# A change to a kernel

A Trainium2 kernel in raw Bass. Each change is traced through the code before it is run; then its result is given, and at the end why.

## The inputs

From the reference program:

~~~python
D_MODEL = 1024
BATCH = 1
SEQ = 128
DEPTH = 2
DEC_BATCH = 1
DEC_SEQ = 256
PAST_LEN = 128
GRID_W = 64
BRANCH_W = 512
N_BRANCH = 4
H_A = 4
DH_A = 128
MLSTM_CHUNK = 128
H_B = 8
DH_B = 64
NA_ROWS = 8
NA_COLS = 16
NA_QCB = 16
NA_KSPAN = 32
H_C = 8
KV_C = 2
DH_C = 64
SWA_WINDOW = 128
SWA_BLK = 128
H_D = 4
DH_D = 64
QBLK = 128
N_GROUPS = 4
EXP_PER_GROUP = 4
N_EXPERTS = N_GROUPS * EXP_PER_GROUP
TOP_K_INNER = 2
D_EXPERT = 256
ROPE_BASE = 10000.0
EPS = 1e-6
IN_SPLITS = (H_A * DH_A, H_A * DH_A, H_A * DH_A, H_A * DH_A, 2 * H_A, 2 * H_A,
             H_B * DH_B, H_B * DH_B, H_B * DH_B,
             H_C * DH_C, KV_C * DH_C, KV_C * DH_C,
             H_D * 2 * DH_D, H_D * 2 * DH_D, H_D * 2 * DH_D,
             N_BRANCH * D_MODEL)
N_IN = sum(IN_SPLITS)
kernel_name = 'hybrid_diffusion_trunk_step'
F32 = jnp.float32
~~~

The reference program's inputs, by name, type and shape:

~~~text
x_prompt: float32 [1, 128, 1024]
x_sample: float32 [1, 256, 1024]
cache_nat_k: float32 [1, 2, 128, 8, 64]
cache_nat_v: float32 [1, 2, 128, 8, 64]
cache_swa_k: float32 [1, 2, 128, 2, 64]
cache_swa_v: float32 [1, 2, 128, 2, 64]
cache_diff_k: float32 [1, 2, 128, 4, 128]
cache_diff_v: float32 [1, 2, 128, 4, 128]
state_mlstm_C: float32 [1, 2, 2, 4, 128, 128]
state_mlstm_n: float32 [1, 2, 2, 4, 128]
state_mlstm_m: float32 [1, 2, 2, 4]
c: float32 [1, 1024]
c_ctx: float32 [1024]
norm_mix: float32 [2, 1024]
norm_ffn: float32 [2, 1024]
norm_final: float32 [1024]
w_mod: float32 [2, 1024, 6144]
b_mod: float32 [2, 6144]
w_in: float32 [2, 1024, 10000]
mlstm_i_bias: float32 [2, 2, 4]
mlstm_f_bias: float32 [2, 2, 4]
mlstm_norm: float32 [2, 512]
nat_rpb: float32 [2, 8, 15, 31]
swa_sink: float32 [2, 8]
diff_lq1: float32 [2, 64]
diff_lk1: float32 [2, 64]
diff_lq2: float32 [2, 64]
diff_lk2: float32 [2, 64]
diff_subln: float32 [2, 128]
w_branch: float32 [2, 4, 512, 1024]
w_out: float32 [2, 1024, 1024]
router_group: float32 [2, 1024, 4]
router_expert: float32 [2, 1024, 16]
w_exp_gate: float32 [2, 16, 1024, 256]
w_exp_up: float32 [2, 16, 1024, 256]
w_exp_down: float32 [2, 16, 256, 1024]
~~~

## The kernel

This version passes the check below. Parts that the changes do not touch are left out, as marked.

~~~python
from contextlib import ExitStack
import numpy as np
import concourse.bass as bass
from concourse import mybir
F32 = mybir.dt.float32
F32R = mybir.dt.float32r
ALU = mybir.AluOpType
ACT = mybir.ActivationFunctionType
AX = mybir.AxisListType.X
P = 128
D = 1024
DEPTH = 2
T_LAT, T_CTX, PAST = 256, 128, 128
# ... lines 14 to 20 left out
KD = D // P
EPS = 1e-6
NEG = -1e30
CHUNKS = [("proj", s, 512, 4) for s in ("Aq", "Ak", "Av", "Ao", "Bq", "Bk", "Bv", "Cq")]
CHUNKS += [("proj", "Ckv", 256, 2)]
CHUNKS += [("proj", s, 512, 4) for s in ("Dq", "Dk", "Dv")]
for _n in range(4):
    for _h in range(2):
        CHUNKS += [("gate", (_n, _h), 512, 4), ("branch", (_n, _h), 512, 2)]
CHUNKS += [("wout", _h, 512, 4) for _h in range(2)]
CHUNK_NO = {c[1] if c[0] == "proj" else c[:2]: i for i, c in enumerate(CHUNKS)}
GEMM = []
for _c, (_kind, _arg, _w, _nu) in enumerate(CHUNKS):
    GEMM += [(_c, _i, _nu) for _i in range(_nu)]
NG = len(GEMM)
FIRST_UNIT = {}
for _g, (_c, _i, _nu) in enumerate(GEMM):
    if _i == 0:
        FIRST_UNIT[_c] = _g
LAST_UNIT = {c: FIRST_UNIT[c] + CHUNKS[c][3] - 1 for c in FIRST_UNIT}
GRP = 4
NT = GRP + (TILES * P - GRP) // P
UNITS = [(_e, _u) for _e in (0, 1) for _u in range(4)] + [(0, 4), (0, 5)]
UNITS += [(_e, _u) for _e in (2, 3) for _u in range(4)]
UNITS += [(_e, _u) for _e in (1, 2, 3) for _u in (4, 5)]
GATED = [UNITS.index((_e, 3)) for _e in range(GRP)]
TURN_HID = (5, 11, 15, 19)
TURN_NEXT = 18
ROW = D + GRP
UT = len(UNITS)
NMOD = 6 * KD
TYPES = "ABCD"
TP = [(ty, w, j) for ty in "ABCD" for w in "qk" for j in range(2 if (ty, w) == ("C", "k") else 4)]
# ... lines 54 to 61 stand in the diff
    after = {g: [] for g in range(-1, NG)}
    def put(g, *steps):
        after[g] += steps
    put(0, ("dma", "stateC"))
    put(4, ("mgate",))
    put(5, ("tp", "A", "q", 0), ("tp", "A", "q", 1))
    put(6, ("tp", "A", "q", 2), ("tp", "A", "q", 3), ("mcum",))
# ... lines 69 to 87 stand in the diff
            at = g + (i if i < 9 else 9 + (i - 9) // 2)
            if i >= 3:
                put(at, ("pv", first + i - 3))
            if 2 <= i < 14:
                put(at, ("pt", first + i - 2))
            if i < 12:
# ... lines 94 to 99 stand in the diff
        put(g - 3 + i // 2, ("tp", "C", "q", i))
    put(g - 1, ("tp", "C", "k", 0), ("tp", "C", "k", 1))
    g = attention(g, 12)
    put(g - 3, ("dma", "keysD"))
    put(g - 1, ("dma", "valuesD"))
    for i in range(4):
        put(g - 3 + i // 2, ("tp", "D", "q", i))
        put(g - 2 + i // 2, ("tp", "D", "k", i))
    g = attention(g, 24)
# ... lines 109 to 116 stand in the diff
            put(36 + j, ("modv", j // KD))
            put(37 + j, ("modt", j // KD))
# ... lines 119 to 127 stand in the diff
    steps += [("mod", j) for j in range(8, 16)] + [("modv", 1), ("modt", 1), ("dma", "saveX"), ("norm", 0), ("prepare",)]
    for g in range(NG):
        steps.append(("gemm", g))
        steps += after[g]
    branch3 = steps.index(("gemm", FIRST_UNIT[CHUNK_NO["branch", (3, 0)]]))
    assert d_done < NG
    late = [s for s in steps[branch3:] if s in [("to", 1, i) for i in range(4)] or s in (("hn", 1), ("hr", 1)) or
            (s[0] in ("sc", "pt", "pv") and s[1] >= 24)]
    steps = steps[:branch3] + late + [s for s in steps[branch3:] if s not in late]
    steps += [("norm", 1), ("route",)] + [("mod", j) for j in range(40, NMOD)]
    steps += [("modv", 5), ("modt", 5), ("gt", 1), ("experts",), ("end",)]
    return steps
SCHEDULE = schedule()
TP_NO = {s[1:]: i for i, s in enumerate(s for s in SCHEDULE if s[0] == "tp")}
assert set(TP_NO) == set(TP)
STREAM = [s for s in SCHEDULE if s[0] in ("mod", "gemm")]
NU = len(STREAM) + GRP * UT
RAW = 6
CONV = 3
NBLOCK = NT * UT // RAW
assert UT % RAW == 0 and len(STREAM) % RAW == 0 and NG % CONV == 0 and UT % CONV == 0
POS_OF = [p for p, s in enumerate(STREAM) if s[0] == "gemm"]
MODPOS = [p for p, s in enumerate(STREAM) if s[0] == "mod"]
PC_NMIX, PC_NFFN, PC_BMOD, PC_N = 0, KD, 2 * KD, 2 * KD + NMOD
PCOLS = PC_N + 2 * H_A
ROWS = {}
_o = 0
# ... lines 155 to 164 left out
    def at(self, layer, index):
        return self.handle, self.value(layer, index)
# ... lines 167 to 170 left out
def program(nc, a, out, counts):
    ctx = ExitStack()
    with ctx:
# ... lines 174 to 188 left out
        pA = sb("pA", [P, 4, TILES, 512])
# ... lines 190 to 201 left out
        hs = nc.alloc_sbuf_tensor_at("hs", [P, ROW], F32, offset=bhi0_at + 4 * (TILES + 1) * D)
        yo = nc.alloc_sbuf_tensor_at("yo", [P, D], F32, offset=pB_at)
        h_sorted = nc.dram_tensor("h_sorted", (NT * P, ROW), F32, kind="Internal").ap()
        y_sorted = nc.dram_tensor("y_sorted", (NT * P, D), F32, kind="Internal").ap()
# ... lines 206 to 210 left out
        sig = sb("sig", [P, TILES, 512])
        cst, nrow = sig[:, 2, :], sig[0:1, 0:2, :]
# ... lines 213 to 241 left out
        gate = sb("gate", [P, GRP])
# ... lines 243 to 254 left out
        Ckv = pC[:, :, 512:768]
        gbc = pC[:, :, :].rearrange("p t n -> p (t n)")[:, 0:2 * D].rearrange("p (c n) -> p c n", c=2)
        merged = [pA[:, 3, :, :], pB[:, 2, :, :]]
        slot = {"Aq": pA[:, 0], "Ak": pA[:, 1], "Av": pA[:, 2], "Ao": pA[:, 3], "Bq": pB[:, 0], "Bk": pB[:, 1],
                "Bv": pB[:, 2], "Cq": Cq, "Ckv": Ckv, "Dq": pA[:, 1], "Dk": pA[:, 2], "Dv": pA[:, 0]}
        zeros = sig[:, :, :].rearrange("p t n -> p (t n)")[:, 0:ROW]
        hid = sig[:, :, :].rearrange("p t n -> p (t n)")[:, 0:TILES * DEXP].rearrange("p (t n) -> p t n", t=TILES)
        gact = sig[:, :, :].rearrange("p t n -> p (t n)")[:, TILES * DEXP:].rearrange("p (t n) -> p t n", t=TILES)
# ... lines 263 to 266 left out
        S = ctx.enter_context(nc.psum_tensor("S", [P, 2, 512], F32))
# ... lines 268 to 285 left out
        tp_pe, tp_act, rope_dve = sg("tp_pe"), sg("tp_act"), sg("rope_dve")
        diag_pool, m1_pe, mmax_dve, mexp_act, ms_dve = (sg("diag_pool"), sg("m1_pe"), sg("mmax_dve"), sg("mexp_act"),
                                                        sg("ms_dve"))
        kw_pool, m2_pe, sT_act, m3_pe, mh_dve = sg("kw_pool"), sg("m2_pe"), sg("sT_act"), sg("m3_pe"), sg("mh_dve")
        mc_act, ct_dve, m_out = sg("mc_act"), sg("ct_dve"), sg("m_out", 16)
# ... lines 291 to 314 left out
        dve_ord, act_ord, pool_ord = sg("dve_ord"), sg("act_ord"), sg("pool_ord")
# ... lines 316 to 332 left out
        def evacuated(c, t):
            if CHUNKS[c][0] in ("proj", "gate"):
                return ev_act, TILES * sum(CHUNKS[i][0] in ("proj", "gate") for i in range(c)) + t
            return ev_dve, TILES * sum(CHUNKS[i][0] not in ("proj", "gate") for i in range(c)) + t
        def pooled(c, t):
            n = sum(CHUNKS[i][0] == "wout" or (CHUNKS[i][0] == "branch" and CHUNKS[i][1][0] > 0) for i in range(c))
            return TILES * n + t
        def load_bias(sp, need, l, b):
            ty, t, j = AU[BIASED[b]]
            if ty == "B":
# ... lines 343 to 349 left out
        def route(dve, need, own, tt):
# ... lines 351 to 363 left out
            gmax, m1, m2 = rw[:, :, 5:6], rw[:, :, 6:7], rw[:, :, 13:14]
# ... lines 365 to 372 left out
            first_max(eg, m1, sel1)
# ... lines 374 to 376 left out
            rt_dve.of(tt(rw[:, :, 12:13], m2, m1, ALU.subtract))
# ... lines 378 to 384 left out
            own(tt(hn[:, :, D:ROW], sel1, b4(rw[:, :, 15:16]), ALU.mult))
# ... lines 386 to 389 left out
            two, size, tiles, base, first, slot = (rw[:, 1, 60:64], rw[:, 0, 60:64], rw[:, 0, 64:68], rw[:, 0, 68:72],
# ... lines 391 to 411 left out
            own(V.tensor_reduce(slot, cum, AX, ALU.add))
            slot_dve.of(V.tensor_scalar(slot_at[:, :].unsqueeze(2), slot, -1.0, None, ALU.add))
        block = ctx.enter_context(nc.Block())
        @block.sync
        def _(sp):
            rows = a["tokens"]
            for dst, src in ((ident[:, :], a["ident"]), (tri[:, :, :], a["tri"]), (cmask[:, :, :], a["cmask"]),
                             (rope_t[:, :, :], a["rope"]), (cond[:, :, :], a["cond"]),
                             (order[:, :], a["order"]), (x[:, 0, :], rows[0]), (x[:, 1, :], rows[1]), (x[:, 2, :], rows[2])):
                sp.dma_start(dst, src).then_inc(const_in, 16)
            with sp.Fori(0, DEPTH) as l:
# ... lines 423 to 449 left out
                for s in SCHEDULE:
# ... lines 451 to 455 left out
                    elif s == ("dma", "params"):
# ... lines 457 to 461 left out
                    elif s == ("dma", "saveX"):
                        x_saved.of(sp.dma_start(a["x_scratch"].rearrange("t p n -> p t n"), x))
                    elif s == ("dma", "stateC"):
                        ct_in.of(sp.dma_start(cT[:, :, :], layer_of("state_C").rearrange("a p h n -> p (a h) n")))
                    elif s == ("dma", "outB"):
                        for w, n in (("k", "Bk"), ("v", "Bv")):
                            need(*evacuated(CHUNK_NO[n], 2))
                            kv_out["B"].of(sp.dma_start(out["nat_" + w][bass.ds(l, 1)].rearrange("a p n -> p (a n)"),
                                                        slot[n][:, 2, :]))
                    elif s == ("dma", "outC"):
                        need(*evacuated(CHUNK_NO["Ckv"], 2))
                        for w, o in (("k", 0), ("v", 128)):
                            kv_out["C"].of(sp.dma_start(out["swa_" + w][bass.ds(l, 1)].rearrange("a p n -> p (a n)"),
                                                        Ckv[:, 2, o:o + 128]))
                    elif s == ("dma", "outD"):
                        for w, n in (("k", "Dk"), ("v", "Dv")):
                            need(*evacuated(CHUNK_NO[n], 2))
                            kv_out["D"].of(sp.dma_start(out["diff_" + w][bass.ds(l, 1)].rearrange("a p n -> p (a n)"),
                                                        slot[n][:, 2, :]))
                    elif s[0] == "m3" and MU[s[1]][1] == 2:
                        d = MU[s[1]][0]
                        sp.wait_ge(*mc_act.at(l, d))
                        m_out.of(sp.dma_start(out["C"][bass.ds(l * 2 + d, 1)].rearrange("a h v k -> v (a h) k"),
                                              cst.rearrange("p (h k) -> p h k", h=H_A)))
                        m_out.of(sp.dma_start(out["n"][bass.ds(l * 2 + d, 1)], nrow[0:1, d, :]))
                        sp.wait_ge(*mh_dve.at(l, s[1]))
                        m_out.of(sp.dma_start(out["m"][bass.ds(l * 2 + d, 1)], mst[0:1, 8 + 4 * d:12 + 4 * d]))
                    elif s[0] == "dma" and s[1] in ("loadB", "keysC", "keysD"):
# ... lines 490 to 501 left out
                    elif s[0] == "dma" and s[1] in ("valuesC", "valuesD"):
# ... lines 503 to 518 left out
                    elif s == ("dma", "gate1"):
                        needs((g_out, 0), (pv_pe, 23))
                        load_gate(0)
                    elif s == ("dma", "loadX"):
                        needs((kv_out["D"], 1), (th_act, 7))
# ... lines 524 to 562 left out
            for s, n in ((kv_out["B"], 2), (kv_out["C"], 2), (kv_out["D"], 2), (m_out, 6), (x_saved, 1), (g_out, 2)):
                sp.wait_ge(s.handle, 16 * n * DEPTH)
        @block.gpsimd
        def _(pool):
            pool.memset(ones[:, :], 1.0).then_inc(start_dve, 1)
            for i, v in enumerate((-0.5, 1.0 / D, 1.0 / P, EPS, 0.5)):
# ... lines 569 to 580 left out
            with pool.Fori(0, DEPTH) as l:
# ... lines 582 to 595 left out
                def rstd(dst, src, n, width, signal):
                    own(nc.gpsimd.tensor_tensor(dst, src, cval[:, 1 if n == D else 2, 0:width], ALU.mult))
# ... lines 598 to 600 left out
                for s in SCHEDULE:
                    if s[0] == "norm":
                        pool.wait_ge(*sq_act.at(l, 3 * s[1] + 2))
                        if first:
                            pool.wait_ge(start_dve, 6)
                            first = False
                        rstd_pool.of(rstd(st[:, 0:3], st[:, 0:3], D, 3, None))
                        if s[1] == 0:
                            split(0)
                            split(1)
                        for c in range(1, KD, 2):
                            pool.wait_ge(*hf_dve.at(l, KD * s[1] + c))
                            pool.wait_ge(*hh_act.at(l, KD * s[1] + c))
                            hl_pool.of(nc.gpsimd.tensor_tensor(hlo[:, c, :], probT[:, 1, 0, :],
                                                               hhi[:, c, :].bitcast(F32), ALU.subtract))
                    elif s[0] == "gemm":
                        g = s[1]
                        if g + 2 < NG:
                            split(g + 2)
                        c, i, n = GEMM[g]
                        kind, arg = CHUNKS[c][:2]
                        if i == n - 1 and kind == "branch" and arg[0] > 0:
                            for t in range(TILES):
                                need(*evacuated(c, t))
                                ev_pool.of(nc.gpsimd.tensor_tensor(merged[arg[1]][:, t, :], merged[arg[1]][:, t, :],
                                                                   sig[:, t, :], ALU.add))
                        if i == n - 1 and kind == "wout":
                            for t in range(TILES):
# ... lines 629 to 635 stand in the diff
                        if m:
                            pool.wait_ge(*m1_pe.at(l, m - 1))
                        dv = bias[:, :, :].rearrange("p a n -> p (a n)")[:, 0:512].rearrange("p (h n) -> p h n", h=4)
                        diag_pool.of(nc.gpsimd.tensor_tensor(
                            dv, ident[:, :].unsqueeze(1).to_broadcast([P, 4, P]),
                            cc[:, t, 4 * d:4 * d + 4].unsqueeze(2).to_broadcast([P, 4, P]), ALU.mult))
                    elif s[0] == "m2" and s[1] in MUPD:
                        m = s[1]
                        d, t = MU[m]
                        pool.wait_ge(*mexp_act.at(l, m))
                        need(*evacuated(CHUNK_NO["Ak"], t))
                        if m:
                            pool.wait_ge(*m3_pe.at(l, m - 1))
                        kw_pool.of(nc.gpsimd.tensor_tensor(
                            vc[:, :].rearrange("p (h n) -> p h n", h=4),
                            slot["Ak"][:, t, :].rearrange("p (h n) -> p h n", h=4),
                            ms[:, m % 2, 24:28].unsqueeze(2).to_broadcast([P, 4, P]), ALU.mult))
                    elif s == ("dma", "loadB"):
                        pool.wait_ge(*m1_pe.at(l, len(MU) - 1))
                        wide1 = ones[:, :].unsqueeze(1).to_broadcast([P, 2, P])
                        bz_pool.of(nc.gpsimd.tensor_tensor(bias[:, :, T_LAT:], wide1, wide1, ALU.subtract))
                    elif s[0] == "hr":
                        i = s[1]
                        pool.wait_ge(*hs_dve.at(l, 3 * i + 2))
                        own(rstd(st[:, 3:15], st[:, 3:15], P, 12, None))
                        f = cval[:, 4, :] if i == 0 else row("lam", 1, 2).to_broadcast([P, 12])
                        hr_pool.of(nc.gpsimd.tensor_tensor(st[:, 3:15], st[:, 3:15], f, ALU.mult))
# ... lines 663 to 670 left out
                    elif s == ("experts",):
                        def gates(i):
                            pool.wait_ge(*q_t.in_tile(l, i, 2, 1))
                            q_gate.of(nc.gpsimd.tensor_tensor(gate[:, :], hs[:, D:ROW], ones[:, 0:GRP], ALU.mult))
# ... lines 675 to 693 left out
            nc.gpsimd.tensor_scalar(st[:, 0:3], st[:, 0:3], 1.0 / D, EPS, ALU.mult, ALU.add).then_inc(fin_rstd_pool, 1)
# ... lines 695 to 697 left out
        def _(act):
# ... lines 699 to 701 left out
            with act.Fori(0, DEPTH) as l:
# ... lines 703 to 719 left out
                for s in SCHEDULE:
                    if s[0] == "norm":
# ... lines 722 to 724 left out
                        else:
                            need(kv_out["B"], 1)
                        for t in range(TILES):
                            if w == 1:
                                act.wait_ge(*ev_pool.at(l, pooled(CHUNK_NO["wout", 1], t)))
                            sq_act.of(nc.scalar.activation(xn[:, t, :], x[:, t, :], ACT.Square,
                                                           accum_out=st[:, t:t + 1]))
                        if w == 0:
                            split(0)
                            split(1)
                        def back(c):
                            act.wait_ge(*nb_pe.at(l, c))
                            nb_act.of(nc.scalar.activation(hn[:, :, c * P:(c + 1) * P], S[:, c % 2, 0:384]
                                                            .rearrange("p (t n) -> p t n", t=TILES), ACT.Copy))
                        act.wait_ge(*rstd_pool.at(l, w))
                        xn_act.of(nc.scalar.activation(xn[:, 1, :], x[:, 1, :], ACT.Copy, scale=st[:, 1:2]))
                        for c in range(KD):
                            act.wait_ge(*hf_dve.at(l, KD * w + c))
                            hh_act.of(nc.scalar.activation(hhi[:, c, :], probT[:, c % 2, 0, :], ACT.Copy))
                            if w and c:
                                back(c - 1)
                        if w:
                            back(KD - 1)
                    elif s[0] == "gemm":
                        g = s[1]
                        if g + 2 < NG:
                            split(g + 2)
                        c, i, n = GEMM[g]
                        kind, arg = CHUNKS[c][:2]
                        if i == n - 1 and kind in ("proj", "gate"):
                            for t in range(TILES):
# ... lines 756 to 762 stand in the diff
                                            act.wait_ge(*ev_pool.at(l, pooled(cb, t)))
                                        else:
                                            need(*evacuated(cb, t))
                                    ev_act.of(nc.scalar.activation(sig[:, t, :], G[:, t, :], ACT.Tanh, scale=0.5))
                                else:
                                    w = CHUNKS[c][2]
                                    if arg == "Aq" and t == 0:
                                        act.wait_ge(*x_saved.at(l, 0))
                                    if t == 0 and arg == "Dq":
                                        act.wait_ge(*m3_pe.at(l, 3))
                                    if t == 0 and arg == "Dk":
                                        act.wait_ge(*m3_pe.at(l, 5))
                                    if t == 0 and arg == "Dv":
                                        act.wait_ge(*to_pe.at(l, 3))
                                    ev_act.of(nc.scalar.activation(
                                        slot[arg][:, t, :], G[:, t, 0:w], ACT.Copy,
                                        scale=DH_A ** -0.5 if arg == "Ak" else 1.0))
                    elif s == ("prepare",):
                        act.wait_ge(*par_in.at(l, 2))
                        smh_act.of(nc.scalar.activation(smhi[:, :, :], small[:, :, :], ACT.Copy))
                        act.wait_ge(*lam_dve.at(l, 0))
                        lam_act.of(nc.scalar.activation(lam[:, 2:4], lam[:, 0:2], ACT.Exp))
                    elif s[0] == "modv":
                        g = s[1]
                        act.wait_ge(*mod_pe.at(l, KD * g + KD - 1))
                        if g:
                            act.wait_ge(*modt_pe.at(l, g - 1))
                        if g == 2:
                            act.wait_ge(*tp_pe.at(l, TP_NO["C", "k", 1]))
# ... lines 792 to 797 left out
                    elif s[0] == "tp":
                        ty, w, j = s[1:]
                        i = TP_NO[ty, w, j]
                        act.wait_ge(*tp_pe.at(l, i))
# ... lines 802 to 806 left out
                    elif s[0] == "m1":
# ... lines 808 to 819 left out
                    elif s[0] == "m3" and MU[s[1]][1] == 2:
                        m = s[1]
                        d = MU[m][0]
                        act.wait_ge(*m3_pe.at(l, m))
                        if d:
                            act.wait_ge(*m_out.at(l, 2))
                        else:
                            act.wait_ge(zero_out, 16 * NT)
                        nc.scalar.activation(nrow[0:1, d, :], S[0:1, 0, :], ACT.Copy)
                        mc_act.of(nc.scalar.activation(cst, T[:, 0, :], ACT.Copy))
                    elif s[0] == "sc":
                        u = s[1]
                        ty, t, j = AU[u]
                        act.wait_ge(*nm_dve.at(l, u))
                        w = 384 if t < 2 else 128
                        for m in range(2):
                            src = prob[:, u % 2, m, 0:w] if u in BIASED else S[:, m, 0:w]
                            e = nc.scalar.activation(prob[:, u % 2, m, 0:w], src, ACT.Exp,
                                                     bias=am[:, u % 2, m:m + 1], accum_out=am[:, u % 2, 2 + m:3 + m])
                        if ty == "C":
                            e = nc.scalar.activation(am[:, u % 2, 6:8], am[:, u % 2, 4:6], ACT.Exp)
                        ex_act.of(e)
                    elif s[0] == "pt":
                        u = s[1]
                        w = 384 if AU[u][1] < 2 else 128
                        act.wait_ge(*pt_pe.at(l, u))
                        pa_act.of(nc.scalar.activation(probT[:, u % 2, 0, 0:w], T[:, 0, 0:w], ACT.Copy))
                    elif s[0] == "pv":
                        u = s[1]
                        ty, t, j = AU[u]
                        act.wait_ge(*pv_pe.at(l, u))
                        if ty == "D":
                            yd_act.of(nc.scalar.activation(slot["Dq"][:, t, j * P:(j + 1) * P], O[:, 0:P], ACT.Copy))
                        else:
# ... lines 854 to 859 stand in the diff
                        tanh_act.of(nc.scalar.activation(slot["Ao"], slot["Ao"], ACT.Tanh, scale=0.5))
                    elif s[0] == "to":
                        i, j = s[1:]
                        act.wait_ge(*to_pe.at(l, 4 * i + j))
                        if (i, j) == (1, 0):
                            need(*unit_done(LAST_UNIT[CHUNK_NO["branch", (0, 1)]]))
                        th_act.of(nc.scalar.activation(bhi[0][:, j, :], T[:, j % 2, 0:384], ACT.Copy))
                    elif s[0] == "gt":
                        act.wait_ge(*gt_pe.at(l, s[1]))
                        if s[1]:
                            act.wait_ge(*g_out.at(l, 0))
                        gr_act.of(nc.scalar.activation(grow[:, :], T[0:16, 1, 0:P], ACT.Copy))
                    elif s[0] == "mt":
                        c = s[1]
                        act.wait_ge(*mt_pe.at(l, c))
                        mh_act.of(nc.scalar.activation(hhi[:, c, :], T[:, c % 2, 0:384], ACT.Copy, scale=0.5))
                    elif s == ("route",):
                        small_out(1, 20)
                        act.wait_ge(*rt_dve.at(l, 0))
                        rt_act.of(nc.scalar.activation(rw[:, :, 0:5], rw[:, :, 8:13], ACT.Exp))
                    elif s == ("experts",):
                        def high(i, n):
                            p = len(STREAM) + n
                            w = w_in[p % RAW]
                            act.wait_ge(w.handle, w.value(l, p // RAW) + i * (16 * (UT // RAW)))
                            act.wait_ge(*e_unit.in_tile(l, i, UT, n - CONV))
                            hi_done.of(nc.scalar.activation(whi[:, n % CONV, :], raw[:, n % RAW, :], ACT.Copy))
# ... lines 887 to 927 left out
        def _(pe):
# ... lines 929 to 932 left out
            with pe.Fori(0, DEPTH) as l:
# ... lines 934 to 952 left out
                for s in SCHEDULE:
# ... lines 954 to 998 left out
                    elif s[0] == "gemm":
# ... lines 1000 to 1004 left out
                        if i == 0 and kind == "branch":
                            need(*((tl_dve, 3), (ol_dve, 11), (ol_dve, 23), (tl_dve, 7))[arg[0]])
                        for t in range(TILES):
                            if i == 0 and c > 0:
                                need(*evacuated(c - 1, t))
                            for k in range(ku):
                                kk = i * ku + k
                                if kind == "branch":
# ... lines 1013 to 1015 left out
                                if kind == "wout" and arg == 0 and t == 0:
# ... lines 1017 to 1061 left out
                    elif s[0] == "tp":
                        ty, w, j = s[1:]
                        i = TP_NO[ty, w, j]
                        if ty in "AB":
                            need(*evacuated(CHUNK_NO[ty + w], 2))
                            src = slot[ty + w]
                        else:
                            if ty == "C":
                                need(rope_dve, 4)
                                if w == "q":
                                    need(*evacuated(CHUNK_NO["Cq"], 2))
                            else:
                                need(rope_dve, 8)
                                need(*evacuated(CHUNK_NO["D" + w], 2))
                            src = slot[ty + w] if (ty, w) != ("C", "k") else None
# ... lines 1077 to 1081 left out
                        tp_pe.of(mm)
                        read[f"T{i % 2}"] = (tp_act, i)
                    elif s[0] == "m1":
                        m = s[1]
                        d, t = MU[m]
# ... lines 1087 to 1096 left out
                    elif s[0] == "m2":
                        m = s[1]
                        d, t = MU[m]
# ... lines 1100 to 1102 left out
                        if t < 2:
# ... lines 1104 to 1106 left out
                            else:
                                need(ct_dve, MU.index((d, 1 - t)))
# ... lines 1109 to 1118 left out
                    elif s[0] == "m3":
                        m = s[1]
                        d, t = MU[m]
                        sT = probT[:, m % 2].rearrange("p a n -> p (a n)")
                        need(sT_act, m)
                        need(*evacuated(CHUNK_NO["Av"], t))
# ... lines 1125 to 1127 left out
                        for h in range(4):
                            v = slot["Av"][:, t, h * P:(h + 1) * P]
# ... lines 1130 to 1142 left out
                        read["T1"] = read["O"] = read["S0"] = (mh_dve, m)
# ... lines 1144 to 1149 left out
                    elif s[0] == "sc":
                        u = s[1]
                        ty, t, j = AU[u]
                        kj = j // 2 if ty == "C" else j
                        i = "BCD".index(ty)
                        need(tp_act, max(TP_NO[ty, "q", j], TP_NO[ty, "k", kj]))
# ... lines 1156 to 1168 left out
                    elif s[0] == "pt":
# ... lines 1170 to 1172 left out
                        maps = 1 if ty == "D" else 2
# ... lines 1174 to 1182 left out
                    elif s[0] == "pv":
# ... lines 1184 to 1186 left out
                        if ty != "D":
# ... lines 1188 to 1192 left out
                        def values(b, lo, n):
                            if b is None:
                                return vc[:, lo:lo + n]
                            return {"B": slot["Bv"], "C": Ckv[:, :, 128:256], "D": slot["Dv"]}[ty][:, b, lo:lo + n]
                        for m in range(1 if ty == "D" else 2):
                            for i, b in enumerate(blocks):
                                pr = probT[:, u % 2, m, i * P:(i + 1) * P]
                                fl = dict(start=(i == 0), stop=(i == len(blocks) - 1))
                                if ty == "D":
                                    mm = nc.tensor.matmul(O[:, 0:P], pr, values(b, j * P, P), **fl)
                                else:
                                    lo = 64 * (2 * j + m if ty == "B" else j // 2)
                                    mm = nc.tensor.matmul(O[64 * m:64 * m + 64, 0:P], values(b, lo, 64), pr, **fl)
                        pv_pe.of(mm)
                        read["O"] = (yd_act, u - 24) if ty == "D" else (ol_dve, u)
                    elif s[0] == "to":
# ... lines 1209 to 1211 left out
                        for t in range(TILES):
                            mm = nc.tensor.transpose(T[:, j % 2, t * P:(t + 1) * P],
                                                     slot["AD"[i] + "q"][:, t, j * P:(j + 1) * P], ident[:, :])
# ... lines 1215 to 1222 left out
                    elif s[0] == "mt":
                        c = s[1]
                        b = CHUNK_NO["branch", (3, c // 4)]
# ... lines 1226 to 1232 left out
                    elif s == ("experts",):
# ... lines 1234 to 1284 left out
                        need(*evacuated(CHUNK_NO["wout", 1], 2))
# ... lines 1286 to 1290 left out
        def _(dve):
# ... lines 1292 to 1302 left out
            with dve.Fori(0, DEPTH) as l:
# ... lines 1304 to 1318 left out
                for s in SCHEDULE:
# ... lines 1320 to 1366 left out
                    elif s[0] == "gemm":
# ... lines 1368 to 1370 left out
                        if i == n - 1 and kind == "branch":
                            for t in range(TILES):
                                dve.wait_ge(*tile_pe.at(l, TILES * c + t))
                                need(*evacuated(c - 1, t))
                                dst = merged[arg[1]][:, t, :] if arg[0] == 0 else sig[:, t, :]
                                if arg == (0, 0):
                                    dve.wait_ge(*to_pe.at(l, 3))
                                if arg == (0, 1):
                                    dve.wait_ge(*pv_pe.at(l, 11))
                                    need(kv_out["B"], 1)
                                ev_dve.of(V.scalar_tensor_tensor(dst, sig[:, t, :], 1.0, G[:, t, :], ALU.add, ALU.mult))
                        if i == n - 1 and kind == "wout":
                            dve.wait_ge(*g_in.at(l, 1))
                            for t in range(TILES):
                                dve.wait_ge(*tile_pe.at(l, TILES * c + t))
                                if arg == 0:
                                    dve.wait_ge(*x_in.at(l, 0))
                                    dve.wait_ge(*ev_pool.at(l, pooled(CHUNK_NO["branch", (3, 1)], t)))
                                else:
                                    dve.wait_ge(*ev_pool.at(l, pooled(c - 1, t)))
                                ev_dve.of(tt(sig[:, t, :], G[:, t, :], gbc[:, t // 2, arg * 512:(arg + 1) * 512], ALU.mult))
                    elif s == ("mgate",):
                        dve.wait_ge(*mg_pe.at(l, 0))
                        g3 = O[:, 0:48].rearrange("p (t n) -> p t n", t=TILES)
                        own(tt(gi[:, :, :], g3[:, :, 0:8], row("ib").unsqueeze(1).to_broadcast([P, TILES, 8]), ALU.add),
                            tt(gf[:, :, :], g3[:, :, 8:16], row("fb").unsqueeze(1).to_broadcast([P, TILES, 8]), ALU.add))
                        mg_dve.of(V.scalar_tensor_tensor(ga[:, :, :], gf[:, :, :], -1.0, gf[:, :, :], ALU.mult, ALU.min))
                        dve.wait_ge(*ln_act.at(l, 0))
                        lf_dve.of(V.scalar_tensor_tensor(lf[:, :, :], gf[:, :, :], 0.0, ga[:, :, :], ALU.min, ALU.subtract))
                    elif s == ("mcum",):
                        dve.wait_ge(*mb_pe.at(l, 0))
                        own(V.tensor_copy(bt[:, :, :], O[:, 64:112].rearrange("p (t n) -> p t n", t=TILES)))
                        cc_dve.of(tt(cc[:, :, :], gi[:, :, :], bt[:, :, 0:8], ALU.subtract))
                    elif s[0] == "rope":
                        ty, w, t = s[1:]
# ... lines 1406 to 1412 stand in the diff
                        src = slot[ch][:, t, 0:64 * nh]
                        if t == 2:
                            for cp in range(2):
# ... lines 1416 to 1423 stand in the diff
                        sn = rope_t[:, t, 64:96].rearrange("p (f n) -> p f n", f=2).unsqueeze(1).to_broadcast([P, nh, 2, 16])
                        own(tt(r1.rearrange("p (h n) -> p h n", h=nh), src.rearrange("p (h n) -> p h n", h=nh),
                               rope_t[:, t, 0:64].unsqueeze(1).to_broadcast([P, nh, 64]), ALU.mult),
                            tt(u5[:, :, :, 0, :], s5[:, :, :, 1, :], sn, ALU.mult),
                            tt(u5[:, :, :, 1, :], s5[:, :, :, 0, :], sn, ALU.mult))
                        r15 = r1.rearrange(pr, h=nh, f=2, c=2)
                        for cp in range(2 if ch == "Ckv" else 1):
                            if ch == "Ckv":
                                dst = kdup[:, t, :, cp, :].rearrange("p h (f c n) -> p h f c n", f=2, c=2)
                            else:
                                dst = s5
                            a1 = tt(dst[:, :, :, 0, :], r15[:, :, :, 0, :], u5[:, :, :, 0, :], ALU.subtract)
                            dve_ord.of(a1)
                            chain[0] += 1
                            a2 = tt(dst[:, :, :, 1, :], r15[:, :, :, 1, :], u5[:, :, :, 1, :], ALU.add)
                            if cp == 1:
                                rope_dve.of(a2)
                            elif ch != "Ckv":
                                rope_dve.of(a2)
                    elif s[0] == "m1":
                        m = s[1]
                        d, t = MU[m]
                        q = ms[:, m % 2]
                        W = prob[:, m % 2].rearrange("p a n -> p (a n)")[:, 0:512]
                        m0 = mst[:, 4 * d:4 * d + 4] if t < 2 else zst[:, :]
                        b = bt[:, t, 4 * d:4 * d + 4]
                        tot = bt[:, t, 8 + 4 * d:12 + 4 * d]
# ... lines 1451 to 1466 left out
                    elif s[0] == "m3":
                        m = s[1]
                        d, t = MU[m]
                        q = ms[:, m % 2]
                        W = prob[:, m % 2].rearrange("p a n -> p (a n)")[:, 0:512]
                        ya = slot["Aq"][:, t, :]
# ... lines 1473 to 1484 left out
                        if m in (0, 1, 2):
                            mh_dve.of(tt(heads(ya), heads(num), wide(q[:, 52:56]), ALU.mult))
                        else:
                            own(tt(heads(W), heads(num), wide(q[:, 52:56]), ALU.mult))
                            mh_dve.of(tt(ya, ya, W, ALU.add))
# ... lines 1490 to 1495 left out
                    elif s[0] == "sc":
# ... lines 1497 to 1509 left out
                        if ty == "C":
# ... lines 1511 to 1517 left out
                        if ty == "C":
                            own(tt(q[:, 2:4], q[:, 2:4], q[:, 6:8], ALU.add))
                        own(V.reciprocal(q[:, 10:12], q[:, 2:4]))
                        if ty == "D":
                            own(V.tensor_scalar(prob[:, u % 2, 0, 0:w], prob[:, u % 2, 0, 0:w], q[:, 10:11], None, ALU.mult),
                                V.tensor_scalar(q[:, 11:12], q[:, 11:12], lam[:, 5:6], None, ALU.mult))
                            pn_dve.of(V.scalar_tensor_tensor(prob[:, u % 2, 0, 0:w], prob[:, u % 2, 1, 0:w], q[:, 11:12],
                                                             prob[:, u % 2, 0, 0:w], ALU.mult, ALU.add))
                        else:
                            for m in range(2):
                                ins = V.tensor_scalar(prob[:, u % 2, m, 0:w], prob[:, u % 2, m, 0:w], q[:, 10 + m:11 + m],
                                                      None, ALU.mult)
                            pn_dve.of(ins)
                    elif s[0] == "pt" and AU[s[1]][0] != "D":
                        u = s[1]
                        w = 384 if AU[u][1] < 2 else 128
                        dve.wait_ge(*pt_pe.at(l, u))
                        pb_dve.of(V.tensor_copy(probT[:, u % 2, 1, 0:w], T[:, 1, 0:w]))
                    elif s[0] == "pv" and AU[s[1]][0] != "D":
                        u = s[1]
                        ty, t, j = AU[u]
                        n = TYPES.index(ty)
                        dve.wait_ge(*oh_act.at(l, u))
                        blk = (slice(None), j, slice(t * P, (t + 1) * P))
                        ol_dve.of(tt(blo[n][blk], O[:, 0:P], bhi[n][blk].bitcast(F32), ALU.subtract))
                    elif s[0] == "hn":
                        i = s[1]
                        y = slot["AD"[i] + "q"]
                        if i == 1:
                            dve.wait_ge(*yd_act.at(l, 11))
                        for t in range(TILES):
                            own(tt(prob[:, t % 2].rearrange("p a n -> p (a n)")[:, 0:512], y[:, t, :], y[:, t, :], ALU.mult))
                            hs_dve.of(V.tensor_reduce(st[:, 3 + 4 * t:7 + 4 * t],
                                                      heads(prob[:, t % 2].rearrange("p a n -> p (a n)")[:, 0:512]), AX,
                                                      ALU.add))
                    elif s[0] == "hr":
                        i = s[1]
                        y = slot["AD"[i] + "q"]
                        dve.wait_ge(*hr_pool.at(l, i))
                        if i == 0:
                            dve.wait_ge(*tanh_act.at(l, 0))
                        for t in range(TILES):
                            if i == 0:
                                o = slot["Ao"][:, t, :]
                                own(tt(heads(y[:, t, :]), heads(y[:, t, :]), wide(st[:, 3 + 4 * t:7 + 4 * t]), ALU.mult),
                                    V.scalar_tensor_tensor(o, o, 1.0, row("anorm"), ALU.add, ALU.mult))
                                hn_dve.of(tt(y[:, t, :], y[:, t, :], o, ALU.mult))
                            else:
                                own(tt(heads(y[:, t, :]), heads(y[:, t, :]), wide(st[:, 3 + 4 * t:7 + 4 * t]), ALU.mult))
                                hn_dve.of(tt(heads(y[:, t, :]), heads(y[:, t, :]),
                                             row("subln").unsqueeze(1).to_broadcast([P, 4, P]), ALU.mult))
                    elif s[0] == "to":
                        i, j = s[1:]
                        dve.wait_ge(*th_act.at(l, 4 * i + j))
                        tl_dve.of(tt(blo[0][:, j, :], T[:, j % 2, 0:384], bhi[0][:, j, :].bitcast(F32), ALU.subtract))
                    elif s[0] == "mt":
                        c = s[1]
                        dve.wait_ge(*mh_act.at(l, c))
                        ml_dve.of(V.scalar_tensor_tensor(hlo[:, c, :], T[:, c % 2, 0:384], 0.5, hhi[:, c, :].bitcast(F32),
                                                         ALU.mult, ALU.subtract))
                    elif s == ("route",):
                        route(dve, need, own, tt)
                    elif s == ("experts",):
# ... lines 1581 to 1590 left out
                        def one_tile(i, last):
                            def hidden(e):
# ... lines 1593 to 1598 left out
                                e_hid.of(V.scalar_tensor_tensor(hid[:, e % 2, :], ga_, gate[:, e:e + 1], b[:, DEXP:],
# ... lines 1600 to 1622 left out
                    elif s == ("end",):
                        dve.wait_ge(*g_in.at(l, 3))
                        dve.wait_ge(*m_out.at(l, 5))
# ... lines 1626 to 1638 left out
def _constants():
# ... lines 1640 to 1648 left out
    rope = np.concatenate([np.stack([cos, cos], 2).reshape(T_LAT, 64), sin.reshape(T_LAT, 32)], 1)
    rope = rope.reshape(2, P, 96).transpose(1, 0, 2).astype(f)
    k = np.arange(T_LAT)
    window = np.where(np.abs(k[None, :] - k[:, None]) <= 128, 0, NEG).reshape(2, P, T_LAT).astype(f)
    return {"ident": np.eye(P, dtype=f), "tri": tri, "cmask": cmask, "rope": rope, "swa_mask": window,
# ... lines 1654 to 1663 left out
def _stream(i):
    units = np.empty((DEPTH, NU, P, 1024), np.float32)
    o = {}
    at = 0
    for name, n in (("Aq", 512), ("Ak", 512), ("Av", 512), ("Ao", 512), ("gates", 16), ("Bq", 512), ("Bk", 512), ("Bv", 512),
                    ("Cq", 512), ("Ckv", 256), ("Dq", 512), ("Dk", 512), ("Dv", 512), ("gt", 4 * D)):
        o[name] = at
        at += n
    def put(dst, w, k, cols):
        n = cols.stop - cols.start
        for j, kk in enumerate(k):
            dst[:, :, j * n:(j + 1) * n] = w[:, kk * P:(kk + 1) * P, cols]
    for p, (what, g) in enumerate(STREAM):
# ... lines 1677 to 1686 left out
        elif kind == "gate":
            lo = o["gt"] + arg[0] * D + arg[1] * 512
            put(dst, i["w_in"], k, slice(lo, lo + 512))
        elif kind == "branch":
# ... lines 1691 to 1705 left out
def _layout(i):
# ... lines 1707 to 1735 left out
    arrays = {
        "units": stream, "tokens": np.concatenate([i["x_sample"][0].reshape(2, P, D), i["x_prompt"][0].reshape(1, P, D)]),
# ... lines 1738 to 1742 left out
_OUTS = {"tokens": (TILES, P, D), "nat_k": (DEPTH, P, 512), "nat_v": (DEPTH, P, 512), "swa_k": (DEPTH, P, 128),
         "swa_v": (DEPTH, P, 128), "diff_k": (DEPTH, P, 512), "diff_v": (DEPTH, P, 512),
         "C": (DEPTH * 2, H_A, DH_A, DH_A), "n": (DEPTH * 2, 512), "m": (DEPTH * 2, 4)}
def _build(nc, arrays, counts):
    a = {k: nc.dram_tensor("in_" + k, v.shape, mybir.dt.from_np(v.dtype), kind="ExternalInput").ap()
         for k, v in arrays.items()}
    a["x_scratch"] = nc.dram_tensor("x_scratch", (TILES, P, D), F32, kind="Internal").ap()
# ... lines 1750 to 1752 left out
def kernel(**inputs):
# ... lines 1754 to 1762 left out
    return (o["tokens"][2].reshape(1, T_CTX, D), o["tokens"][0:2].reshape(1, T_LAT, D),
# ... lines 1764 to 1766 left out
            o["C"].reshape(1, L, 2, H_A, DH_A, DH_A), o["n"].reshape(1, L, 2, H_A, DH_A), o["m"].reshape(1, L, 2, H_A))
~~~

## The check

Each version is built for the chip and then run in the instruction-level simulator with its race detector on. The run must end, and the outputs must be finite and agree with the reference within bounds. A version can fail by a data race, a semaphore race, a deadlock, NaN or inf, wrong values, a read of memory that it has not written, or a refusal by the build. The simulator fills memory that was never written with NaN and refuses most reads of bytes that still belong to an earlier tile.

## Change 1, to the kernel above

~~~diff
--- before.py
+++ after.py
@@ -54,8 +54,9 @@
 MU = [(0, 0), (1, 1), (0, 2), (1, 2), (0, 1), (1, 0)]
 MUPD = [0, 1, 2, 3]
 AU = [(ty, t, j) for ty in "BCD" for t in range(TILES) for j in range(4)]
-ROPE = [("C", "q", 0), ("C", "q", 1), ("C", "k", 0), ("C", "k", 1), ("C", "k", 2),
+ROPE = [("C", "q", 0), ("C", "k", 0), ("C", "k", 2), ("C", "q", 1), ("C", "k", 1),
         ("D", "q", 0), ("D", "q", 1), ("D", "k", 0), ("D", "k", 1)]
+ROPE_AFTER = (41, 42, 42, 43, 44, 46, 47, 48, 49)
 BIASED = [u for u, (ty, t, j) in enumerate(AU) if ty in "BC" and t < 2]
 SMALL = 36
 def schedule():
@@ -69,19 +70,17 @@
     put(9, ("tp", "A", "k", 0), ("tp", "A", "k", 1))
     put(10, ("tp", "A", "k", 2), ("tp", "A", "k", 3))
     for m in range(len(MU)):
+        put(9 + 4 * m, ("md", m))
         put(11 + 4 * m, ("m1", m))
         put(13 + 4 * m, ("m2", m))
         put(14 + 4 * m, ("m3", m))
     put(LAST_UNIT[CHUNK_NO["Bv"]] + 2, ("dma", "outB"))
-    put(LAST_UNIT[CHUNK_NO["Ckv"]] + 1, ("rope", "C", "q", 0), ("rope", "C", "k", 0), ("rope", "C", "k", 2))
-    put(LAST_UNIT[CHUNK_NO["Ckv"]] + 2, ("rope", "C", "q", 1), ("rope", "C", "k", 1), ("dma", "outC"))
+    put(LAST_UNIT[CHUNK_NO["Ckv"]] + 2, ("dma", "outC"))
     put(35, ("dma", "loadB"), ("hn", 0))
     put(38, ("hr", 0))
     for i in range(4):
         put(36 + i, ("tp", "B", "q", i), ("tp", "B", "k", i))
         put(41 + i, ("to", 0, i))
-    put(LAST_UNIT[CHUNK_NO["Dk"]] + 1, ("rope", "D", "q", 0), ("rope", "D", "q", 1))
-    put(LAST_UNIT[CHUNK_NO["Dk"]] + 2, ("rope", "D", "k", 0), ("rope", "D", "k", 1))
     put(LAST_UNIT[CHUNK_NO["Dv"]] + 2, ("dma", "outD"))
     def attention(g, first):
         for i in range(12 + 3):
@@ -94,6 +93,8 @@
                 put(at, ("sc", first + i))
         return g + 12
     g = attention(40, 0)
+    for at, r in zip(ROPE_AFTER, ROPE):
+        put(at, ("rope",) + r)
     put(g - 3, ("dma", "keysC"))
     put(g - 1, ("dma", "valuesC"))
     for i in range(4):
@@ -109,8 +110,8 @@
     put(g, ("hn", 1))
     put(g + 1, ("hr", 1))
     for i in range(4):
-        put(g + 3, ("to", 1, i))
-    d_done = g + 3
+        put(g + 5, ("to", 1, i))
+    d_done = g + 5
     for j in range(16, 40):
         put(36 + j, ("mod", j))
         if j % KD == KD - 1:
@@ -119,9 +120,9 @@
     put(36 + 25, ("gt", 0))
     put(g - 12, ("dma", "gate1"))
     for c in range(4):
-        put(LAST_UNIT[CHUNK_NO["gate", (3, 1)]], ("mt", c))
+        put(FIRST_UNIT[CHUNK_NO["branch", (3, 1)]], ("mt", c))
     for c in range(4, 8):
-        put(LAST_UNIT[CHUNK_NO["branch", (3, 1)]], ("mt", c))
+        put(FIRST_UNIT[CHUNK_NO["wout", 0]] + 1, ("mt", c))
     put(max(d_done, LAST_UNIT[CHUNK_NO["gate", (3, 0)]]), ("dma", "loadX"))
     steps = [("mod", j) for j in range(4)] + [("dma", "params")] + [("mod", j) for j in range(4, 8)]
     steps += [("modv", 0), ("modt", 0)]
@@ -629,7 +630,7 @@
                                 need(*evacuated(c, t))
                                 xs = x[:, t, arg * 512:(arg + 1) * 512]
                                 ev_pool.of(nc.gpsimd.tensor_tensor(xs, xs, sig[:, t, :], ALU.add))
-                    elif s[0] == "m1":
+                    elif s[0] == "md":
                         m = s[1]
                         d, t = MU[m]
                         pool.wait_ge(*cc_dve.at(l, 0))
@@ -756,7 +757,7 @@
                                 act.wait_ge(*tile_pe.at(l, TILES * c + t))
                                 if kind == "gate":
                                     if CHUNKS[c - 1][0] == "proj":
-                                        act.wait_ge(*rope_dve.at(l, 8))
+                                        act.wait_ge(*m_out.at(l, 5))
                                     if c >= 14 and CHUNKS[c - 1][0] == "branch":
                                         cb = c - 1
                                         if CHUNKS[cb][1][0] > 0:
@@ -854,6 +855,7 @@
                             n = TYPES.index(ty)
                             if u == 12:
                                 need(kv_out["B"], 1)
+                                act.wait_ge(*rope_dve.at(l, 8))
                             oh_act.of(nc.scalar.activation(bhi[n][:, j, t * P:(t + 1) * P], O[:, 0:P], ACT.Copy))
                     elif s == ("hn", 0):
                         need(*evacuated(CHUNK_NO["Ao"], 2))
@@ -1406,7 +1408,7 @@
                         if s[1:] != ROPE[0]:
                             dve.wait_ge(*rope_dve.at(l, rope_dve.n - 1))
                         else:
-                            dve.wait_ge(*m_out.at(l, 5))
+                            dve.wait_ge(*tp_pe.at(l, TP_NO["B", "k", 3]))
                         ch = "Ckv" if (ty, w) == ("C", "k") else ty + w
                         need(*evacuated(CHUNK_NO[ch], t))
                         nh = 2 if ch == "Ckv" else 8
@@ -1416,8 +1418,8 @@
                                 ins = V.tensor_copy(kdup[:, t, :, cp, :], src.rearrange("p (h n) -> p h n", h=2))
                             rope_dve.of(ins)
                             continue
-                        r1 = sig[:, 0, 0:64 * nh]
-                        r2 = sig[:, 1, 0:64 * nh]
+                        r1 = slot["Bq"][:, 0, 0:64 * nh]
+                        r2 = slot["Bq"][:, 1, 0:64 * nh]
                         pr = "p (h f c n) -> p h f c n"
                         s5 = src.rearrange(pr, h=nh, f=2, c=2)
                         u5 = r2.rearrange(pr, h=nh, f=2, c=2)
~~~

### Trace

1. Hunks in order.
   - `ROPE` is reordered and `ROPE_AFTER` gives nine unit numbers.
   - A new step `("md", m)` is put at 9+4m. The old rope puts are removed; `outC` stays at LAST(Ckv)+2.
   - Ropes are put after `attention(40, 0)`.
   - `("to",1,i)` and `d_done` move from g+3 to g+5.
   - `mt` 0-3 move to FIRST(branch 3,1), and `mt` 4-7 to FIRST(wout 0)+1.
   - Pool writes the diagonal into `bias` at `md` instead of `m1`.
   - ACT's first gate evacuation waits `m_out` 5 instead of `rope_dve` 8.
   - ACT waits `rope_dve` 8 at pv u=12.
   - The first DVE rope waits `tp_pe` of B k 3 instead of `m_out` 5.
   - Scratch `r1`, `r2` move from `sig` to `slot["Bq"]` tiles 0 and 1.

2. Unit numbers. Aq to Cq take 0-31, Ckv 32-33, Dq 34-37, Dk 38-41, Dv 42-45, gate(0,0) 46-49, branch(0,0) 50-51, gate(0,1) 52-55 and branch(0,1) 56-57. Each further pair takes 6 units: gate(3,0) 82-85, branch(3,0) 86-87, gate(3,1) 88-91, branch(3,1) 92-93. wout0 takes 94-97 and wout1 98-101. The attention calls return 52, 64 and 76.

3. Rope order and counts. `zip` gives C q0 at 41, C k0 and k2 at 42, C q1 at 43, C k1 at 44, D q0 46, D q1 47, D k0 48, D k1 49. Schedule order equals `ROPE` order, so `s[1:] != ROPE[0]` singles out the one scheduled first. Each rope gives one `rope_dve` increment: q and D by `elif ch != "Ckv"`, k by `cp == 1`, k2 by `rope_dve.of(ins)`. Indices are 0-8. The C ropes hold 0-4, so PE's `need(rope_dve, 4)` still covers all C ropes, and 8 is the last D rope.

4. Are ropes early enough for PE? `tp C q` 0 comes at g-3 = 49, after index 4 at 44. `tp D` comes from 61, after index 8 at 49. Inputs: Cq is evacuated at unit 31, Ckv at 33, Dq at 37, Dk at 41, and `need(*evacuated(CHUNK_NO[ch], t))` remains. No backward wait arises in DVE's queue.

5. Is Bq dead when DVE writes it? Its printed readers are the B transposes. They sit at 36-39 as q i then k i, so B k 3 at 39 is the last B transpose. The wait `tp_pe.at(l, TP_NO["B","k",3])` is met after all of them, since the Trainium skill's TensorE page says matmuls complete in program order. PE waited for Bq's evacuation before reading, so ACT's write is ordered too. `outB` sends only Bk and Bv. Closed for the readers.

6. Does the scratch fit? `slot["Bq"]` is `pB[:, 0]`, with tiles of 512 columns. `[:, 0, 0:64*nh]` is [P,512] or [P,128], as in `sig`. Both operands are fp32 SBUF at partition 0, legal for VectorE. `own` writes `r1` and `r2` before `a1`, `a2` read them. The next rope waits for the previous `rope_dve` before overwriting them.

7. Who reuses Bq afterwards? The declarations of `bhi` and `blo` are left out. At u=12 the code has `need(kv_out["B"], 1)` before writing `bhi[2]`, which ties C's output buffers to pB. The new `rope_dve` 8 wait stands there. pv 12 is put at 55, the last rope at 49, so the wait can be met. `blo[2]` is written by DVE after `oh_act`, hence after the same wait. B attention writes `bhi[1]` from 43; no printed line places it over Bq. `yo` at `pB_at` belongs to the experts phase, long after PE has needed `rope_dve` 8.

8. `sig` after the change. `cst` and `nrow` live there and are read by the state DMAs. Units m=2 and m=3 have t=2, giving three `m_out` each, indices 0-5. ACT's gate(0,0) evacuation at 49 waits index 5, the full total, so all reads have landed. The m3 step of m=3 is at 26, so SP reaches it in time. No rope touches `sig` now, so dropping the `rope_dve` wait is sound. DVE first touches `sig` at branch(0,0), after `need(*evacuated(c - 1, t))`, which inherits ACT's wait. `mst` still has DVE's `m_out` 5 wait at `end`.

9. D ropes beside `outD`. `outD` at 47 reads Dk tile 2. The D ropes write tiles 0 and 1 only. `outC` at 35 reads Ckv tile 2, and the C k ropes only read Ckv and write `kdup`. Disjoint.

10. `md`. For m=0 it is at 9, after `mcum` at 6, and waits `cc_dve` 0. For m=3 it is at 21 with m1(3) at 23. For m=5 it is at 29 with m1(5) at 31. At 9+4m, `m2`(m-1) was put earlier, so Pool does m2(m-1), then md(m). md(m) waits `m1_pe` m-1, issued by PE at 7+4m. Could Pool's m2 wait on a diagonal not yet made? m2(m-1) waits `mexp_act` m-1, which depends on m1(m-1) and diagonal m-1, produced four units earlier. It also waits `m3_pe` m-2 at 6+4m. No cycle. `loadB` at 35 still waits the last `m1_pe`. The printed chains simply skip an `md` step on other engines. The bodies of DVE's m1 are left out; the overwrite guard, `m1_pe`, is unchanged.

11. `to` 1 at 81. `hn` 1 is at 76, `hr` 1 at 77. `tl_dve` 7 is needed by branch(3,0) at 86, and all four steps precede it. The `late` list takes only steps beyond branch3, so it does not catch them. `loadX` is at max(81,85)=85, as before, and needs `th_act` 7 from 81. Holds.

12. `mt` 0-3 after 92. They read `merged[0]`, whose last Pool add is at 87. They overwrite `hhi` 0-3, last read by gate(3,1) at 89, earlier in PE's queue. ACT reaches them after its evacuation of gate(3,1) at 91. DVE does `mt` 0-3, then branch(3,1)'s evacuation at 93, which nothing in `mt` 0-3 needs.

13. `mt` 4-7 after 95. wout has four units over KD=8, so unit 94 uses kk 0,1, unit 95 uses 2,3, unit 96 uses 4,5 and unit 97 uses 6,7. The transposes come just before their first use. If PE waited for index 7 at unit 94 there would be a deadlock. The guard is `if kind == "wout" and arg == 0 and t == 0` inside the k loop, with no test of i; its body is left out. Its place in the loop fits a wait per kk, which is met: 0-3 for 94 and 95, 4-7 for 96 and 97. `merged[1]` is complete at Pool's 93. The weight splits for 96 and 97 are made in steps 94 and 95, before ACT's `mt` 4, so PE is not starved.

14. PSUM for the moved `mt`: they use T while wout uses G, and ACT and DVE drain T in the same order as before. DVE's first wout evacuation is at 97, after ml 4-7 in its queue. No circular wait appears.

15. Weighing. No printed line shows a fault. The riskiest new access is DVE's rope scratch in Bq. It is closed before by the `tp_pe` B k 3 wait and after by ACT's `rope_dve` 8 wait at u=12. The remaining uncertainty is the unseen placement of `bhi[1]` and the unseen wait body for wout. The forecast is that the version passes.

Verdict before the run: it passes the check (chance of passing: 86 in 100).

### Result

The version failed with a data race.

~~~text
RaceCondition: Single-core race (core 0)
READ(pA) without proper synchronization with prior op WRITE(pA) which is DVE instruction #167, but this READ is only synchronized with DVE instructions through #166.
Prior Instruction I-10723 : DVE TensorTensor wait:S[dve_ord]>=R[DVE_tmp_10720] out=[dt.float32@pA_set:[[6144, 128], [1, 512]]] in=[dt.float32@pA_set:[[6144, 128], [1, 512]], dt.float32@prob_set+768:[[1536, 128], [1, 512]]] op=AluOpType.add  update:S[mh_dve]++1
Current Instruction I-10724 : DVE TensorTensor out=[dt.float32@prob_set:[[1536, 128], [1, 512]]] in=[dt.float32@pA_set:[[6144, 128], [1, 512]], dt.float32@pA_set:[[6144, 128], [1, 512]]] op=AluOpType.mult  update:S[dve_ord]++1
~~~

## Trying a fix

The prior write, I-10723, is `mh_dve.of(tt(ya, ya, W, ALU.add))`: `pA` at offset 0 is Aq tile 0, and `prob` at +768 makes `m % 2` one, so m = 5, `MU[5] = (1, 0)`. The reader, I-10724, is the square of `y[:, 0, :]` in `hn` 0. It is the next DVE instruction and waits for nothing; DVE program order alone does not protect a read after a write.

The m3 step of m = 5 is at 34 and `hn` 0 at 35. Formerly all five C ropes stood between them, and their waits on `rope_dve` ordered DVE behind the add. Removing those two puts exposed the gap.

A repair must make `hn` 0 wait for `mh_dve` index 5. Waiting there keeps the ropes in their new places and also protects W in `prob`, which `hn` overwrites. `hn` 1 has its own `yd_act` wait.

~~~diff
--- before.py
+++ after.py
@@ -1548,4 +1548,6 @@
                         if i == 1:
                             dve.wait_ge(*yd_act.at(l, 11))
+                        else:
+                            dve.wait_ge(*mh_dve.at(l, len(MU) - 1))
                         for t in range(TILES):
                             own(tt(prob[:, t % 2].rearrange("p a n -> p (a n)")[:, 0:512], y[:, t, :], y[:, t, :], ALU.mult))
~~~

Index 5 is the sixth and last `mh_dve` increment of the layer, already issued in DVE's own queue, so the wait can be met and no count changes. It covers all three Aq tiles and the reads of W. The next increments follow it in the next layer. What remains is a fault this one hid: the placement of `bhi[1]` beside the Bq scratch, or the left-out wait before `wout`. A pass is likely. Chance of passing: 83 in 100.

The patched version passed the check.

The run confirms that the added wait closes the reported race and that no second fault stood behind it in the check; the patched version was not run on a chip. The wait cures the fault at the reader and keeps every part of the change. The try's "A repair must make `hn` 0 wait for `mh_dve` index 5" is too strict: a wait before the square on the increment of any DVE compute instruction issued after the add would cover the add too, as the ropes' waits did.

## Why change 1 failed

The deciding rule, from the message, is that DVE issue order does not order a read after a write: the reader needs a wait or an explicit drain that covers the writer's completion. Before the change, each C rope after the first waited on `rope_dve.at(l, rope_dve.n - 1)`, an increment by a DVE instruction issued after the add, which covered the add too. The Trainium skill's VectorE page agrees, but its stale cases are a scalar operand and a tail read, so chip harm for a full 512-column read is unclear.

The trace in hindsight. No step visited `hn` 0. Step 1 lists the removed ropes, step 3 counts their increments in the new order, and step 4 asks whether their inputs are ready and whether they come early enough for PE. The waits that left with the block were not listed against what follows m3(5).

The printed code showed the gap: `put(35, ("dma", "loadB"), ("hn", 0))` now comes next on DVE after m3(5) at 34, and the `hn` branch waits only `if i == 1`. That no left-out line puts an instruction or a wait between the two is known from the message, in which the square follows the add directly and waits for nothing.

Step 15's "No printed line shows a fault" is therefore false. Its ranking of the Bq scratch as the riskiest access looked at the new memory instead of the new neighbours in DVE's queue.

To carry over. When a change moves a block of VectorE steps away, list the waits it held and check each write made before its old place against each read after it on the same engine. A read that relied on the block's waits needs another wait or an explicit drain that covers the writer's completion; the wait may be on the writer's own increment or on that of a later compute instruction of the same engine.
